# A change to a kernel

A Trainium2 kernel in raw Bass. Each change is traced through the code before it is run; then its result is given, and at the end why.

## The inputs

From the reference program:

~~~python
D_MODEL = 1024
BATCH = 1
SEQ = 512
DEPTH = 1
HEAD_DIM = 64
NA_HEADS = 8
NB_HEADS = 8
NB_KV_HEADS = 2
GRID_W = 64
NA_KH_MAX = 8
NA_KW = 16
WIN = 128
BLOCK = 128
ROPE_THETA = 10000.0
D_FF = 2816
EPS = 1e-6
WIDTH_A = NA_HEADS * HEAD_DIM
WIDTH_BQ = NB_HEADS * HEAD_DIM
WIDTH_BKV = NB_KV_HEADS * HEAD_DIM
D_IN = 3 * WIDTH_A + WIDTH_BQ + 2 * WIDTH_BKV + 2 * D_MODEL
SPLITS = (WIDTH_A, 2 * WIDTH_A, 3 * WIDTH_A,
          3 * WIDTH_A + WIDTH_BQ,
          3 * WIDTH_A + WIDTH_BQ + WIDTH_BKV,
          3 * WIDTH_A + WIDTH_BQ + 2 * WIDTH_BKV,
          3 * WIDTH_A + WIDTH_BQ + 2 * WIDTH_BKV + D_MODEL)
DEPTH_2 = 2
N_MIXERS = 2
CONV_K = 4
M_INNER = 2 * D_MODEL
M_HEADS = 4
M_DV = M_INNER // M_HEADS
M_DK = M_DV // 2
M_CHUNK = 64
R_WIDTH = 3 * D_MODEL // 2
R_BLOCKS = 8
R_BS = R_WIDTH // R_BLOCKS
LRU_C = 8.0
N_A = (DEPTH_2 + 1) // 2
N_B = DEPTH_2 // 2
_drawn_inputs = setup_inputs
def setup_inputs(seed=0):
    out = dict(first_inputs(seed))
    for name, value in second_inputs(seed + 1).items():
        if name != "x":
            out[name + "_2"] = value
    return out
def setup_inputs(seed=0):
    import zlib
    import numpy as np
    out = dict(_drawn_inputs(seed))
    spreads = {}
    factors = {'ffn1_norm': 3.975,
     'mix_norm': 8.0,
     'na_rpb': 5.038,
     'sink_logit': 8.0,
     'ffn2_norm': 4.755,
     'm_conv_b_2': 3.162,
     'm_b_i_2': 64.0,
     'm_skip_2': 3.59,
     'r_b_a_2': 55.734,
     'r_b_x_2': 29.102,
     'm_norm_w_2': 3.101}
    for name, (base, spread) in spreads.items():
        noise = np.random.default_rng([zlib.crc32(name.encode()), seed]).standard_normal(out[name].shape)
        drawn = base * np.exp(spread * noise) if base else spread * noise
        out[name] = __import__('jax').numpy.asarray(drawn.astype(out[name].dtype))
    for name, factor in factors.items():
        out[name] = (out[name] * factor).astype(out[name].dtype)
    return out
~~~

## The kernel

This version passes the check below. Parts that the changes do not touch are left out, as marked.

~~~python
import math
from contextlib import ExitStack, contextmanager
import concourse.bass as bass
from concourse import mybir
F32 = mybir.dt.float32
F32R = mybir.dt.float32r
ACT = mybir.ActivationFunctionType
ALU = mybir.AluOpType
AX_X = mybir.AxisListType.X
P = 128
T = 512
D = 1024
DC = D // P
UB = 8
# ... lines 15 to 20 left out
M_HEADS = 4
# ... lines 22 to 32 left out
U_PAIR = 8
# ... lines 34 to 39 left out
U_GATES = U_FFN2 + U_FFN
U_PAIR0 = U_GATES + 81
U_ROUT = U_PAIR0 + 4 * U_PAIR
# ... lines 43 to 51 left out
G_GATES = G_FFN2 + G_FFN
G_PAIR0 = G_GATES + 81
G_PAIR = 6
G_ROUT = G_PAIR0 + 4 * G_PAIR
# ... lines 56 to 59 left out
SW_AT = (0, 512, 896, 1152)
RX_BANKS = (0, 1, 3)
RG_BANKS = (4, 5, 6)
RR_BANKS = (7, 2, 0)
RI_BANKS = (1, 3, 4)
# ... lines 65 to 78 left out
V_PAIR = V_HEAD + M_HEADS * V_PER_HEAD
V_PER_PAIR = 24
V_ALL = V_PAIR + 4 * V_PER_PAIR
GATE_BLOCKS = [(0, 0), (1, 0), (0, 1), (1, 1), (2, 1), (1, 2), (2, 2)]
HALF_BLOCKS = [(1, 0), (1, 2)]
def mlstm_units():
    units = [("G",)] + [("X", 0, c) for c in range(4)] + [("O", 0, 0), ("O", 0, 1), ("O", 0, 3)]
    for h in range(M_HEADS):
# ... lines 87 to 90 left out
        else:
            units += [("V", h, 0), ("V", h, 1), ("O", h, 3)]
            if h < M_HEADS - 1:
                units += [("X", h + 1, 0), ("M", h - 1, 0), ("X", h + 1, 1), ("M", h - 1, 1)]
                units += [("Z", h, 0), ("M", h - 1, 2), ("Z", h, 1), ("Z", h, 2), ("Z", h, 3), ("M", h - 1, 3)]
            else:
                units += [("Z", h, c) for c in range(4)] + [("M", g, k) for g in (h - 1, h) for k in range(4)]
        if h < M_HEADS - 1:
            units += [("X", h + 1, 2), ("X", h + 1, 3), ("O", h + 1, 0), ("O", h + 1, 1)]
    return units
def mlstm_evictions():
    order = [("G",)] + [("X", 0, c) for c in range(4)] + [("O", 0, 0)]
    for h in range(M_HEADS):
        order += [("O", h, 1)]
        m = [("M", h - 1, j) for j in range(8)]
        if h == 0:
            order += [("O", 0, 3), ("O", 0, 2), ("X", 1, 0), ("X", 1, 1)] + [("Z", 0, c) for c in range(4)]
        elif h < M_HEADS - 1:
            order += [("O", h, 2), ("O", h, 3), ("X", h + 1, 0)] + m[0:2] + [("X", h + 1, 1)] + m[2:4]
            order += [("Z", h, 0)] + m[4:6] + [("Z", h, 1), ("Z", h, 2), ("Z", h, 3)] + m[6:8]
        else:
            order += [("O", h, 2), ("O", h, 3)] + [("Z", h, c) for c in range(4)] + m + [("M", h, j) for j in range(8)]
        if h < M_HEADS - 1:
# ... lines 114 to 121 left out
def evicted(*name):
    return G_GATES + M_EVICTS.index(name) + 3
def linear_bank(*name):
    return (G_GATES % 2, 1 - G_GATES % 2, 2)[M_LINEAR.index(name) % 3]
class Lin:
    def __init__(self, c, m=0, i=None):
        self.c, self.m, self.i = c, m, i
    def __add__(self, k):
        return Lin(self.c + k, self.m, self.i)
    def v(self, scale=1):
        return self.c * scale if self.i is None else self.i * (self.m * scale) + self.c * scale
    def half(self):
        return Lin(self.c // 2, self.m // 2, self.i)
    @property
    def slot(self):
        assert self.m % 2 == 0
        return self.c % 2
class Steps:
    def __init__(self, engine, sem):
        self.engine, self.sem, self.at = engine, sem, Lin(0)
# ... lines 142 to 153 left out
def build_program(nc, x_in, w_in, vec_in, bias_in, rope_in, maskb_in, ident_in, causal_in, out):
    ctx = ExitStack()
    with ctx:
        def sb(name, shape, dt=F32, scope=ctx):
            return scope.enter_context(nc.sbuf_tensor(name, shape, dt))
        def sem(name):
            return ctx.enter_context(nc.semaphore(name))
        vecs = sb("vecs", [P, V_ALL])
        ones_r = sb("ones_r", [P, P], F32R)
        ones = ones_r[:, :].bitcast(F32)
# ... lines 164 to 175 left out
        w_hi = sb("w_hi", [P, 2, UB * P], F32R)
        w_lo = sb("w_lo", [P, 2, UB * P], F32R)
# ... lines 178 to 219 left out
        with ExitStack() as s:
# ... lines 221 to 234 left out
            sw_lo = sb("sw_lo", [P, SW_AT[3]], F32R, s)
            sw_hi = sb("sw_hi", [P, SW_AT[3]], F32R, s)
            v_m = sb("v_m", [P, T], F32, s)
            v_hi = sb("v_hi", [P, 3, T], F32R, s)
            v_lo = sb("v_lo", [P, 3, T], F32R, s)
# ... lines 240 to 244 left out
            sw = sb("sw", [P, 1280], F32, s)
# ... lines 246 to 251 left out
            hsum_hi, hsum_lo = sw_lo[:, 0:T], sw_lo[:, T:2 * T]
            VAR_SPLIT = range(M_HEADS - 1)
# ... lines 254 to 256 left out
        with ExitStack() as s:
# ... lines 258 to 260 left out
            rc_hi = sb("rc_hi", [P, 3, T], F32R, s)
            rc_lo = sb("rc_lo", [P, 3, T], F32R, s)
# ... lines 263 to 275 left out
        banks = ctx.enter_context(nc.psum_tensor("banks", [P, 8, T], F32))
        bank = [banks[:, k, :] for k in range(8)]
# ... lines 278 to 287 left out
        unit_used = sem("unit_used")
        half_used = sem("half_used")
        bank_read = sem("bank_read")
# ... lines 291 to 349 left out
        v_m_ready = sem("v_m_ready")
# ... lines 351 to 354 left out
        sw_lo_ready = sem("sw_lo_ready")
        v_lo_ready = sem("v_lo_ready")
# ... lines 357 to 414 left out
        def scores_of(t):
            return banks[:, 4 + 2 * (t % 2):6 + 2 * (t % 2), 0:pair_keys(t)]
# ... lines 417 to 420 left out
        def _(sp):
# ... lines 422 to 435 left out
            for k, m in enumerate(DVE_LAST + POOL_LAST):
# ... lines 437 to 446 left out
        def _(pe):
            def product(o, pairs, n, last_of_unit=False, start=True, stop=True):
                ins = None
                for k, (b, hi, lo) in enumerate(pairs):
                    wh = w_hi[:, n.slot, b * P:(b + 1) * P]
                    wl = w_lo[:, n.slot, b * P:(b + 1) * P]
                    nc.tensor.matmul(o, wh, hi, start=start and k == 0, stop=False)
                    nc.tensor.matmul(o, wh, lo, start=False, stop=False)
                    ins = nc.tensor.matmul(o, wl, hi, start=False, stop=stop and k == len(pairs) - 1)
                if last_of_unit:
                    ins.then_inc(unit_used, 1)
                return ins
            def unit_ready(n):
                pe.wait_ge(lo_ready, (n + 1).v())
            def bank_free(g):
                pe.wait_ge(bank_read, (g + 1).v())
            def linear8(n, g, g_free=None):
                unit_ready(n)
                bank_free(g if g_free is None else g_free)
                product(bank[g.slot][:, :], [(k, u_hi[:, k, :], u_lo[:, k, :]) for k in range(8)], n, True)
            def held_unit(n, k, stat_at=None):
                unit_ready(n)
                for c in range(DC):
                    if c == stat_at:
                        norm_stat(0)
                    product(bank[HELD_BANKS[k]][:, :], [(c, u_hi[:, c, :], u_lo[:, c, :])], n, c == DC - 1,
                            start=c == 0, stop=c == DC - 1)
            def program_start():
                pe.wait_ge(consts, 1)
                for k in range(6):
                    nc.tensor.matmul(bank[7].rearrange("p (a b) -> p a b", a=4), ones[:, :],
                                     ones[:, :].unsqueeze(1).to_broadcast([P, 4, P]), start=True, stop=True)
                n, g = Lin(U_FFN1), Lin(G_FFN1)
                unit_ready(n)
                for k in range(DC):
                    pe.wait_ge(u_lo_ready, k + 1)
                    product(bank[HELD_BANKS[0]][:, :], [(k, u_hi[:, k, :], u_lo[:, k, :])], n, k == DC - 1,
# ... lines 484 to 489 left out
            def first_units(n, g, nu, q):
                def chunk(e, k):
                    product(bank[HELD_BANKS[e]][:, :], [(k, u_hi[:, k, :], u_lo[:, k, :])], n + e, k == DC - 1,
                            start=k == 0, stop=k == DC - 1)
                unit_ready(n)
# ... lines 495 to 498 left out
                unit_ready(n + 1)
# ... lines 500 to 509 left out
            def norm_stat(q):
                if q == 0:
                    pe.wait_ge(sq_added, 9)
                    pe.wait_ge(consts, 5)
                    nc.tensor.matmul(stat[:, :], ones[:, :], sumsq[:, :], start=True, stop=True).then_inc(stat_ready, 1)
                else:
                    pe.wait_ge(sums_lo_ready, min(q, 4))
                    nc.tensor.matmul(stat[:, :], ones_r[:, :], sums_hi, start=True, stop=False)
                    nc.tensor.matmul(stat[:, :], ones_r[:, :], sums_lo, start=False, stop=True).then_inc(stat_ready, 1)
            def ffn(f, q, nu, u0, g0):
# ... lines 520 to 527 left out
                with pe.Fori(0, DC // 2) as i:
                    for e in range(2):
                        n, g = Lin(u0 + 2 * F_CHUNKS + 3 * e, 6, i), Lin(g0 + 2 * F_CHUNKS + e, 2, i)
                        bank_free(g)
                        for part in range(3):
                            unit_ready(n + part)
                            for k in range(8 * part, min(8 * part + 8, F_CHUNKS)):
                                if e == 0 and (k % 8 == 0 or k >= F_CHUNKS - 3):
                                    pe.wait_ge(hid_lo_ready, F_CHUNKS * f + (k + 1 if k >= F_CHUNKS - 3 else min(k + 8, F_CHUNKS - 3)))
                                product(bank[g.slot][:, :], [(k - 8 * part, hid_hi[:, k, :], hid_lo[:, k, :])],
# ... lines 538 to 544 left out
            for t in range(4):
                ins = nc.tensor.matmul(stat[:, t:t + 1], rstd[0:1, t * P:(t + 1) * P], ones[0:1, 0:1], start=True, stop=True)
            ins.then_inc(rcol_ready, 1)
            for part in range(4):
                n = Lin(U_MIX + 8 + part)
                unit_ready(n)
                for t in range(4):
                    tok = slice(t * P, (t + 1) * P)
                    for c in range(2):
                        k = 2 * part + c
                        wh, wl = w_hi[:, n.slot, c * T:(c + 1) * T], w_lo[:, n.slot, c * T:(c + 1) * T]
# ... lines 556 to 558 left out
                ins.then_inc(unit_used, 1)
# ... lines 560 to 565 left out
            def branch_half(c, e, ks=range(4)):
                y_hi, y_lo = ((ya_hi, ya_lo), (yb_hi, yb_lo))[e]
                ins = product(bank[BRANCH_BANKS[c % 4] + e][:, :], [(4 * e + k, y_hi[:, k, :], y_lo[:, k, :]) for k in ks],
# ... lines 569 to 604 left out
            for t in range(N_PAIRS + 2):
# ... lines 606 to 625 left out
                if t < N_PAIRS:
# ... lines 627 to 629 left out
                    if t % 2 == 0:
                        unit_ready(n)
# ... lines 632 to 636 left out
                    product(o[:, :], [(k, u_hi[:, k, :], u_lo[:, k, :]) for k in ks], n, t % 2 == 1,
# ... lines 638 to 644 left out
                if t == N_PAIRS:
                    unit_ready(Lin(U_BR0))
# ... lines 647 to 649 left out
                if t == N_PAIRS + 1:
                    unit_ready(Lin(U_BR0 + 1))
# ... lines 652 to 660 left out
            for c in range(2, DC):
                unit_ready(Lin(U_BR0 + c))
                if c == 2:
                    pe.wait_ge(bank_read, G_BR0 + 2)
                    pe.wait_ge(prob_t_ready, N_PAIRS)
                if c >= 4:
                    pe.wait_ge(bank_read, G_BR0 + 2 * (c - 4) + 2 + 2)
                branch_half(c, 0)
                branch_half(c, 1)
            n = Lin(U_WOUT0)
            unit_ready(n)
            pe.wait_ge(bank_read, G_BR0 + 2 * 6 + 2 + 2)
            for k in range(DC):
                pe.wait_ge(merged_lo_ready, k + 1)
                product(bank[Lin(G_WOUT0).slot][:, :], [(k, merged_hi[:, k, :], merged_lo[:, k, :])], n, k == DC - 1,
                        start=k == 0, stop=k == DC - 1)
            for m in range(1, DC):
                n, g = Lin(U_WOUT0 + m), Lin(G_WOUT0 + m)
                unit_ready(n)
                bank_free(g)
                product(bank[g.slot][:, :], [(k, merged_hi[:, k, :], merged_lo[:, k, :]) for k in range(8)], n, True)
            ffn(1, 2, 2, U_FFN2, G_FFN2)
            def linear_free(*name):
                i = M_LINEAR.index(name)
                if i < 2:
                    pe.wait_ge(bank_read, G_GATES - 2 + i + 3)
                elif i > 2:
                    before = M_LINEAR[i - 3]
                    if before[0] in "QK":
                        pe.wait_ge(qk_read, 4 * before[1] + 2 * "QK".index(before[0]) + before[2] + 1)
                    else:
                        pe.wait_ge(bank_read, evicted(*before))
            def linear(*name):
                n = unit_of(*name)
                unit_ready(n)
                linear_free(*name)
                product(bank[linear_bank(*name)][:, :], [(k, u_hi[:, k, :], u_lo[:, k, :]) for k in range(DC)], n, True)
            def q_or_k(which, h):
                n = unit_of(which, h)
                unit_ready(n)
                for e in range(2):
                    linear_free(which, h, e)
                    for c in range(4):
                        if which == "Q" and e == 0:
                            pe.wait_ge(xc_lo_ready, 4 * h + c + 1)
                        product(bank[linear_bank(which, h, e)][:, :], [(4 * e + c, xch[:, c, :], xcl[:, c, :])],
                                n, e == 1 and c == 3, start=c == 0, stop=c == 3)
            def scores(h):
                if h == 0:
                    pe.wait_ge(rms_ready, 5)
                else:
                    pe.wait_ge(h_ready, 4 * h)
                    pe.wait_ge(m_rms, h)
                if h >= 2:
                    pe.wait_ge(bank_read, evicted("M", h - 2, 7))
                pe.wait_ge(qk_read, 4 * h + 4)
                for si in range(4):
                    o = bank[S_BANKS[si]][:, 0:T - si * P]
                    keys, queries = slice(si * P, (si + 1) * P), slice(si * P, T)
                    for e in range(2):
                        if si < 3:
                            nc.tensor.matmul(o, k_hi[:, e, keys], q_hi[:, e, queries], start=e == 0, stop=False)
                            nc.tensor.matmul(o, k_hi[:, e, keys], q_lo[:, e, queries], start=False, stop=False)
                            ins = nc.tensor.matmul(o, k_lo[:, e, keys], q_hi[:, e, queries], start=False, stop=e == 1)
                        else:
                            ins = nc.tensor.matmul(o, k_end[:, e, :], q_end[:, e, :], start=e == 0, stop=e == 1)
                    ins.then_inc(s_ready, 1)
            def values(h, part):
                n = unit_of("V", h, part)
                unit_ready(n)
                if part == 0:
                    pe.wait_ge(xm_lo_ready, 4 * h + 4)
                    if h == 0:
                        pe.wait_ge(a_col_ready, 1)
                for t in range(4):
                    tok = slice(t * P, (t + 1) * P)
                    if part == 0 and t > 0:
                        pe.wait_ge(sw_ready, 4 * h + t)
                    for c in range(2):
                        k = 2 * part + c
                        wh, wl = w_hi[:, n.slot, c * T:(c + 1) * T], w_lo[:, n.slot, c * T:(c + 1) * T]
                        o = bank[V_BANKS[t]][:, :]
                        nc.tensor.matmul(o, xm_hi[:, k, tok], wh, start=k == 0, stop=False)
                        nc.tensor.matmul(o, xm_lo[:, k, tok], wh, start=False, stop=False)
# ... lines 745 to 774 stand in the diff
                pe.wait_ge(hsum_lo_ready, split_sums(h) + 1)
                nc.tensor.matmul(bank[3][:, :], ones_r[:, :], hsum_hi, start=True, stop=False)
                nc.tensor.matmul(bank[3][:, :], ones_r[:, :], hsum_lo, start=False, stop=True).then_inc(m_stat, 1)
            def var_stat(h):
                if h in VAR_SPLIT:
                    pe.wait_ge(hsum_lo_ready, split_sums(h) + 2)
                    nc.tensor.matmul(bank[3][:, :], ones_r[:, :], hsum_hi, start=True, stop=False)
                    nc.tensor.matmul(bank[3][:, :], ones_r[:, :], hsum_lo, start=False, stop=True).then_inc(m_stat, 1)
                else:
                    pe.wait_ge(h_squared, 4 * h + 4)
                    nc.tensor.matmul(bank[3][:, :], ones[:, :], hsum[:, :], start=True, stop=True).then_inc(m_stat, 1)
            def project(h, k):
                n = unit_of("M", h, k)
                unit_ready(n)
                hi, lo = (yh, yl) if h < M_HEADS - 1 else (xch, xcl)
                for e in range(2):
                    j = 2 * k + e
                    if h < M_HEADS - 2:
                        if j < 4:
                            pe.wait_ge(v_m_ready, 4 * (h + 1) + 4)
                            pe.wait_ge(v_lo_ready, 3 * (h + 1) + 3)
                        else:
                            pe.wait_ge(h_ready, 4 * (h + 1) + j - 4 + 1)
                    elif h == M_HEADS - 2 and j < 4:
                        pe.wait_ge(h_ready, 4 * (h + 1) + j + 1)
                    else:
                        pe.wait_ge(bank_read, evicted("M", h, j - 4) if j >= 4 else evicted("M", h - 1, j + 4))
                    for c in range(4):
                        if j == 0:
                            pe.wait_ge(y_lo_ready, 4 * h + c + 1)
                        ins = product(bank[4 + j % 4][:, :], [(4 * e + c, hi[:, c, :], lo[:, c, :])], n, e == 1 and c == 3,
                                      start=c == 0, stop=c == 3)
                    if h == M_HEADS - 1 and e == 0:
                        ins.then_inc(half_used, 1)
            def linear_chunk(k, *name):
                product(bank[linear_bank(*name)][:, :], [(k, u_hi[:, k, :], u_lo[:, k, :])], unit_of(*name), k == DC - 1,
                        start=k == 0, stop=k == DC - 1)
            unit_ready(unit_of("G"))
            linear_free("G")
            for k in range(DC - 1):
                pe.wait_ge(u_lo_ready, DC * 3 + k + 1)
                linear_chunk(k, "G")
            unit_ready(unit_of("X", 0, 0))
            linear_free("X", 0, 0)
            linear_chunk(0, "X", 0, 0)
            pe.wait_ge(u_lo_ready, DC * 3 + DC)
            linear_chunk(DC - 1, "G")
            for k in range(1, DC):
                if k == 6:
                    pe.wait_ge(sq_added, 45)
                    pe.wait_ge(sums_lo_ready, 3)
                    for b in (3, 4):
                        if b == 3:
                            nc.tensor.matmul(bank[b][:, :], ones[:, :], sumsqb[:, :], start=True, stop=False)
                        nc.tensor.matmul(bank[b][:, :], ones_r[:, :], sums_hi, start=b == 4, stop=False)
                        nc.tensor.matmul(bank[b][:, :], ones_r[:, :], sums_lo, start=False, stop=True).then_inc(stat_ready, 1)
                linear_chunk(k, "X", 0, 0)
            for c in range(1, 4):
                linear("X", 0, c)
            for c in (0, 1, 3):
                linear("O", 0, c)
            for h in range(M_HEADS):
                q_or_k("Q", h)
                q_or_k("K", h)
                if h == 0:
                    pe.wait_ge(gates_dve, 1)
                    for t in range(4):
                        ins = nc.tensor.matmul(bank[7][:, 4 * t:4 * t + 4], g_rows[5][:, t * P:(t + 1) * P], ident[0:4, 0:4],
                                               start=True, stop=True)
                    ins.then_inc(gates_pe, 1)
                linear("O", h, 2)
                if h == 0:
                    linear("X", 1, 0)
                scores(h)
                values(h, 0)
                values(h, 1)
                if h > 0:
                    linear("O", h, 3)
                if h == 0:
                    linear("X", 1, 1)
                elif h < M_HEADS - 1:
                    linear("X", h + 1, 0)
                    project(h - 1, 0)
                    linear("X", h + 1, 1)
                    project(h - 1, 1)
                numerator(h)
                linear("Z", h, 0)
                if 0 < h < M_HEADS - 1:
                    project(h - 1, 2)
                if h > 0:
                    mean_stat(h)
                linear("Z", h, 1)
                if h == 0:
                    mean_stat(h)
                linear("Z", h, 2)
                if h > 0:
                    var_stat(h)
                linear("Z", h, 3)
                if 0 < h < M_HEADS - 1:
                    project(h - 1, 3)
                if h < M_HEADS - 1:
                    linear("X", h + 1, 2)
                    if h == 0:
                        var_stat(h)
                    linear("X", h + 1, 3)
                    linear("O", h + 1, 0)
                    linear("O", h + 1, 1)
                else:
                    for k in range(4):
                        project(h - 1, k)
                    for k in range(4):
                        project(h, k)
            def r_linear(p, k):
                n = Lin(U_PAIR0 + U_PAIR * p + k)
                o = bank[(RX_BANKS + RG_BANKS)[k]]
                unit_ready(n)
                if p > 0 and k < 3:
                    pe.wait_ge(rgates, 6 * (p - 1) + 3 + k)
                elif p > 0:
                    pe.wait_ge(rgates, 6 * p)
                    pe.wait_ge(bank_read, G_PAIR0 + G_PAIR * (p - 1) + k + 3)
                elif k >= 3:
                    pe.wait_ge(bank_read, evicted("M", M_HEADS - 1, k + 1))
                product(o[:, :], [(c, u_hi[:, c, :], u_lo[:, c, :]) for c in range(DC)], n, True)
            def r_first():
                def chunk(k, c):
                    product(bank[RX_BANKS[k]][:, :], [(c, u_hi[:, c, :], u_lo[:, c, :])], Lin(U_PAIR0 + k), c == DC - 1,
                            start=c == 0, stop=c == DC - 1)
                unit_ready(Lin(U_PAIR0))
                for c in range(DC - 2):
                    pe.wait_ge(u_lo_ready, DC * 4 + c + 1)
                    chunk(0, c)
                unit_ready(Lin(U_PAIR0 + 1))
                for c in range(4):
                    chunk(1, c)
                for c in range(DC - 2, DC):
                    pe.wait_ge(u_lo_ready, DC * 4 + c + 1)
                    chunk(0, c)
                for c in range(4, DC - 1):
                    chunk(1, c)
                norm_stat(5)
                chunk(1, DC - 1)
            for p in range(4):
                if p == 0:
                    r_first()
# ... lines 920 to 943 stand in the diff
                    unit_ready(n)
                    if part == 0:
                        if m < 2:
                            pe.wait_ge(bank_read, G_ROUT - 2 + m + 3)
                        else:
                            pe.wait_ge(rgates, 18 + m - 1)
                    for k in range(6):
                        if m == 0:
                            pe.wait_ge(ry_lo_ready, 6 * part + k + 1)
                        product(bank[ROUT_BANKS[m]][:, :], [(k, ry_hi[:, 6 * part + k, :], ry_lo[:, 6 * part + k, :])],
                                n, k == 5, start=part == 0 and k == 0, stop=(part == 1 or m in HALF_LAST) and k == 5)
            def last_tokens(m, h, ks=range(6)):
                n = Lin(U_ROUT + DC + m)
                unit_ready(n)
                tok = TOKENS[h]
                ins = product(bank[TOKEN_BANKS[h][m - HALF_LAST[0]]][:, tok], [(k, ry_hi[:, 6 + k, tok], ry_lo[:, 6 + k, tok]) for k in ks],
                              n, start=0 in ks, stop=5 in ks)
                if 5 in ks:
                    ins.then_inc(tokens_done, 1)
            def last_stat(h):
                pe.wait_ge(tokens_summed, h + 1)
                for t, b in enumerate(STAT_LAST[h]):
                    nc.tensor.matmul(bank[b][:, 0:1], sumsq[:, (2 * h + t) * P:(2 * h + t + 1) * P], ones[:, 0:1], start=True, stop=False)
                pe.wait_ge(tokens_squared, 2 * h + 2)
                for t, b in enumerate(STAT_LAST[h]):
                    ins = nc.tensor.matmul(bank[b][:, 0:1], sq[:, 1, (2 * h + t) * P:(2 * h + t + 1) * P], ones[:, 0:1],
                                           start=False, stop=True)
                ins.then_inc(stat_ready, 1)
            def last_gain(h, b):
                pe.wait_ge(rstd_ready, 7 + h)
                for t in range(2):
                    ins = nc.tensor.matmul(bank[b][:, t * P:(t + 1) * P], rstd_last[:, 2 * h + t:2 * h + t + 1].to_broadcast([P, P]),
                                           ident[:, :], start=True, stop=True)
                ins.then_inc(rcol_ready, 1)
            pe.wait_ge(part_added, 2)
            last_tokens(6, 0)
            pe.wait_ge(bank_read, G_ROUT + 1 + 3)
            last_tokens(6, 1, range(3))
            last_tokens(7, 0)
            pe.wait_ge(bank_read, G_ROUT + 5 + 3)
            last_tokens(6, 1, range(3, 5))
            last_stat(0)
            last_tokens(6, 1, range(5, 6))
            last_tokens(7, 1, range(2))
            last_gain(0, GAIN_LAST[0])
            last_tokens(7, 1, range(2, 6))
            last_stat(1)
            last_gain(1, GAIN_LAST[1])
            last_gain(1, GAIN_LAST[2])
        @block.scalar
        def _(act):
            load_x(act, 0)
            act.dma_start(vecs[:, :], vec_in).then_inc(vec_loaded, 16)
            def split_raw(n):
                act.wait_ge(raw_loaded[n.slot], (n.half() + 1).v(16))
                if n.i is not None or n.c >= 2:
                    act.wait_ge(unit_used, (n + (-1)).v())
                nc.scalar.activation(w_hi[:, n.slot, :], w_raw[:, n.slot, :], ACT.Copy).then_inc(hi_ready, 1)
            def norm_chunk(q, m, nu, gcol):
                act.wait_ge(sq_added, m.v() + 9 * q if m.i is not None else 9 * q + m.c)
                if nu is not None:
                    col = vecs[:, bass.ds(m.v() + gcol, 1)] if m.i is not None else vecs[:, gcol + m.c:gcol + m.c + 1]
                    nc.scalar.activation(at_chunk(u_hi, m), at_chunk(x, m), ACT.Copy, scale=col).then_inc(u_hi_ready, 1)
                nc.scalar.activation(sq[:, m.slot:m.slot + 1, :], at_chunk(x, m), ACT.Square).then_inc(sq_ready, 1)
            def at_chunk(t, m):
                return t[:, bass.ds(m.v(), 1), :] if m.i is not None else t[:, m.c:m.c + 1, :]
            def sums_high(added):
                act.wait_ge(sq_added, added)
                nc.scalar.activation(sums_hi, sumsq[:, :], ACT.Copy).then_inc(sums_hi_ready, 1)
            def norm_rms(q):
                act.wait_ge(stat_ready, q + 1)
                nc.scalar.activation(rms[:, :], stat[:, :], ACT.Sqrt, bias=eps[:, 0:1], scale=1.0 / D).then_inc(rms_ready, 1)
            def double_chunk(m):
                act.wait_ge(sq_added, 27 + m.v(2))
                nc.scalar.activation(at_chunk(u_hi, m), at_chunk(x, m), ACT.Copy, scale=gg[:, bass.ds(m.v(), 1)]).then_inc(u_hi_ready, 1)
                nc.scalar.activation(sq[:, m.slot:m.slot + 1, :], at_chunk(x, m), ACT.Square, scale=EPS ** 0.5).then_inc(sq_ready, 1)
                nc.scalar.activation(sqb[:, m.slot:m.slot + 1, :], at_chunk(x, m), ACT.Square,
                                     scale=vecs[:, bass.ds(m.v() + V_FINAL, 1)]).then_inc(sq_ready, 1)
            def ffn(f, q, q_next, nu_next, gcol, u0, g0):
                def gate_silu(i):
# ... lines 1024 to 1094 left out
            for k in range(5):
                split_raw(Lin(U_MIX + 14 + k))
                act.wait_ge(unit_used, U_MIX + 12 + k + 1)
# ... lines 1098 to 1112 left out
            for t in range(N_PAIRS + 2):
                if t >= 6 and t % 4 == 2:
                    attended_hi(t // 4 - 1)
                if t >= 2:
# ... lines 1117 to 1124 left out
                    src = bank[2][:, :].rearrange("p (e k) -> p e k", e=2) if kind == "a" else banks[:, 1:3, 0:nk]
# ... lines 1126 to 1162 left out
            def x_hi(h, c):
                act.wait_ge(bank_read, evicted("X", h, c))
                if h > 0:
                    act.wait_ge(unit_used, unit_of("V", h - 1, 1).c + 1)
# ... lines 1167 to 1172 left out
            def q_or_k(which, h):
                act.wait_ge(unit_used, unit_of(which, h).c + 1)
# ... lines 1175 to 1179 left out
            def weights_exp(h):
# ... lines 1181 to 1186 left out
                for si in range(4):
                    a = a_col[:, si, h:h + 1]
                    ins = nc.scalar.activation(sw[:, SW_AT[si]:SW_AT[si] + P], nmask[:, si * P:(si + 1) * P], ACT.Exp, bias=a)
                    if si < 3:
                        ins = nc.scalar.activation(sw[:, SW_AT[si] + P:SW_AT[si] + T - si * P], nm[:, h % 2, (si + 1) * P:T], ACT.Exp, bias=a)
                    ins.then_inc(w_exp, 1)
            def o_sigmoid(h, c):
                act.wait_ge(bank_read, evicted("O", h, c))
                nc.scalar.activation(o_sig[:, c, :], o_sig[:, c, :], ACT.Sigmoid).then_inc(o_ready, 1)
            def z_silu(h, c):
                act.wait_ge(bank_read, evicted("Z", h, c))
                nc.scalar.activation(z_act[:, c, :], z_act[:, c, :], ACT.Silu).then_inc(z_ready, 1)
            def v_copies(h):
                act.wait_ge(unit_used, unit_of("V", h, 1).c + 1)
                for t in range(4):
                    dst = v_hi[:, t, :] if t < 3 else v_m[:, :]
                    nc.scalar.activation(dst, bank[V_BANKS[t]][:, :], ACT.Copy).then_inc(v_m_ready, 1)
            def weights_hi(h):
                act.wait_ge(s_ready, 4 * h + 4)
                for si in range(3):
                    act.wait_ge(sw_ready, 4 * h + si + 1)
                    part = slice(SW_AT[si], SW_AT[si + 1])
                    nc.scalar.activation(sw_hi[:, part], sw[:, part], ACT.Copy).then_inc(sw_hi_ready, 1)
# ... lines 1210 to 1227 left out
            def y_hi(h, c):
                act.wait_ge(y_ready, 4 * h + c + 1)
                dst = yh if h < M_HEADS - 1 else xch
# ... lines 1231 to 1312 left out
            for h in range(1, M_HEADS - 1):
# ... lines 1314 to 1317 left out
                hi("M", h - 1, 0)
# ... lines 1319 to 1321 left out
                hi("M", h - 1, 1)
# ... lines 1323 to 1325 left out
                hi("M", h - 1, 2)
# ... lines 1327 to 1336 left out
                hi("M", h - 1, 3)
# ... lines 1338 to 1343 left out
            h = M_HEADS - 1
# ... lines 1345 to 1358 left out
            hi("M", h - 1, 0)
            z_silu(h, 2)
            hi("M", h - 1, 1)
            z_silu(h, 3)
            hi("M", h - 1, 2)
            y_hi(h, 0)
            hi("M", h - 1, 3)
            y_hi(h, 1)
            y_hi(h, 2)
            hi("M", h, 0)
            y_hi(h, 3)
            hi("M", h, 1)
            for m in range(DC):
                if m in (1, 3):
                    hi("M", h, m // 2 + 2)
                elif m in (5, 6):
                    split_raw(Lin(U_PAIR0 + m - 5))
                act.wait_ge(bank_read, evicted("M", h, m))
                norm_chunk(5, Lin(m), 4, V_LN1)
            def r_hi(p, k):
                split_raw(Lin(U_PAIR0 + U_PAIR * p + k))
            def rc_hi_part(p, c):
                act.wait_ge(rconv_ready, 3 * p + c + 1)
                nc.scalar.activation(rc_hi[:, c, :], rc[:, c, :], ACT.Copy).then_inc(rc_hi_ready, 1)
            def r_gate(p):
                act.wait_ge(unit_used, U_PAIR0 + U_PAIR * p + 7)
                for c in range(3):
                    nc.scalar.activation(rgate[:, p % 2, c, :], bank[RR_BANKS[c]][:, :], ACT.Sigmoid,
                                         bias=vecs[:, V_PAIR + V_PER_PAIR * p + 15 + c:V_PAIR + V_PER_PAIR * p + 16 + c]).then_inc(rgates, 1)
            def i_gate(p):
                act.wait_ge(unit_used, U_PAIR0 + U_PAIR * p + 8)
                if p > 0:
                    act.wait_ge(h_scanned, 3 * p)
                for c in range(3):
                    nc.scalar.activation(igate[:, c, :], bank[RI_BANKS[c]][:, :], ACT.Sigmoid,
                                         bias=vecs[:, V_PAIR + V_PER_PAIR * p + 18 + c:V_PAIR + V_PER_PAIR * p + 19 + c]).then_inc(rgates, 1)
            def g_silu(p, c):
                act.wait_ge(bank_read, G_PAIR0 + G_PAIR * p + 3 + c + 3)
# ... lines 1397 to 1484 left out
            for h in range(2):
                for k, m in enumerate(HALF_LAST):
# ... lines 1487 to 1490 left out
                sums = banks[:, STAT_LAST[h][0]:STAT_LAST[h][1] + 1, 0:1].rearrange("p a b -> p (a b)")
# ... lines 1492 to 1496 left out
        def _(dve):
            step = Steps(dve, vec_step)
            nc.vector.memset(ones[:, :], 1.0).then_inc(consts, 1)
# ... lines 1500 to 1505 left out
            def at_chunk(t, m):
                return t[:, bass.ds(m.v(), 1), :] if m.i is not None else t[:, m.c:m.c + 1, :]
            def split_lo(n):
                dve.wait_ge(hi_ready, (n + 1).v())
                nc.vector.tensor_tensor(w_lo[:, n.slot, :], w_raw[:, n.slot, :], w_hi[:, n.slot, :].bitcast(F32), ALU.subtract)\
# ... lines 1511 to 1513 left out
            def unit_done(n):
                dve.wait_ge(unit_used, (n + 1).v())
            def scaled(dst, g, b=None):
                return nc.vector.tensor_tensor(dst, bank[g.slot if b is None else b][:, :], rstd[:, :], ALU.mult)
            def u_lo_chunk(nu, m, gcol, g=None):
                dve.wait_ge(u_hi_ready, m.v() + 8 * nu + 1 if m.i is not None else 8 * nu + m.c + 1)
                g = vecs if g is None else g
                col = g[:, bass.ds(m.v() + gcol, 1)] if m.i is not None else g[:, gcol + m.c:gcol + m.c + 1]
# ... lines 1522 to 1530 left out
            def add_to_x(m, g, factor, b=None):
                nc.vector.scalar_tensor_tensor(at_chunk(x, m), bank[g.slot if b is None else b][:, :].unsqueeze(1), factor, at_chunk(x, m),
                                               ALU.mult, ALU.add).then_inc(bank_read, 1)
            def ffn(f, q, nu_next, gcol, u0, g0, g_next=None):
# ... lines 1535 to 1539 left out
                def held(i, split, gate_ahead=False):
                    unit_done(Lin(u0 + 2 * i))
                    scaled(gate[:, :], None, HELD_BANKS[2 * i]).then_inc(bank_read, 1)
                    if split is not None:
# ... lines 1544 to 1744 left out
            def x_conv(h, c):
                dve.wait_ge(bank_read, evicted("X", h, c))
# ... lines 1747 to 1759 left out
            def weights(h):
                for si in range(4):
                    dve.wait_ge(w_exp, 4 * h + si + 1)
                    dve.wait_ge(s_ready, 4 * h + si + 1)
                    part = sw[:, SW_AT[si]:SW_AT[si] + T - si * P]
                    nc.vector.tensor_tensor(part, bank[S_BANKS[si]][:, 0:T - si * P], part, ALU.mult).then_inc(sw_ready, 1)
# ... lines 1766 to 1771 left out
            def weights_lo(h):
                for si in range(3):
                    dve.wait_ge(sw_hi_ready, 3 * h + si + 1)
                    part = slice(SW_AT[si], SW_AT[si + 1])
                    lo_part(sw_lo[:, part], sw[:, part], sw_hi[:, part]).then_inc(sw_lo_ready, 1)
            def values_lo(h):
                for t in range(3):
                    dve.wait_ge(v_m_ready, 4 * h + t + 1)
                    lo_part(v_lo[:, t, :], bank[V_BANKS[t]][:, :], v_hi[:, t, :]).then_inc(v_lo_ready, 1)
# ... lines 1781 to 1813 left out
            def y_lo(h, c):
                dve.wait_ge(y_hi_ready, 4 * h + c + 1)
                dst, top = (yl, yh) if h < M_HEADS - 1 else (xcl, xch)
                lo_part(dst[:, c, :], hh[:, c, :], top[:, c, :]).then_inc(y_lo_ready, 1)
            def half_add(h, j):
                evict(nc.vector.scalar_tensor_tensor(x[:, j, :], bank[4 + j % 4][:, :], 1.0, x[:, j, :], ALU.mult, ALU.add), "M", h, j)
            def m_add(h, j):
                unit_done(unit_of("M", h, j // 2))
# ... lines 1822 to 1838 left out
            dve.wait_ge(bank_read, evicted("G"))
# ... lines 1840 to 1961 left out
            for h in range(1, M_HEADS - 1):
# ... lines 1963 to 1966 left out
                lo("M", h - 1, 0)
# ... lines 1968 to 1971 left out
                lo("M", h - 1, 1)
# ... lines 1973 to 1979 left out
                lo("M", h - 1, 2)
# ... lines 1981 to 1996 left out
                lo("M", h - 1, 3)
# ... lines 1998 to 2004 left out
            h = M_HEADS - 1
# ... lines 2006 to 2020 left out
            lo("M", h - 1, 0)
            head_rstd(h)
            z_evict(h, 3)
            lo("M", h - 1, 1)
# ... lines 2025 to 2027 left out
            lo("M", h - 1, 2)
# ... lines 2029 to 2031 left out
            lo("M", h - 1, 3)
# ... lines 2033 to 2037 left out
            lo("M", h, 0)
# ... lines 2039 to 2043 left out
            lo("M", h, 1)
            for j in range(DC):
# ... lines 2046 to 2048 left out
                else:
                    m_add(h, j)
                    if j < 4:
                        lo("M", h, j // 2 + 2)
                    elif j == 5:
                        split_lo(Lin(U_PAIR0))
                if j == 6:
                    split_lo(Lin(U_PAIR0 + 1))
# ... lines 2057 to 2060 left out
            def r_lo(p, k):
                split_lo(Lin(U_PAIR0 + U_PAIR * p + k))
            def x_part(p, c):
                unit_done(Lin(U_PAIR0 + U_PAIR * p + c))
                nc.vector.tensor_tensor(xr[:, c, 3:T + 3], bank[RX_BANKS[c]][:, :], rstd[:, :], ALU.mult).then_inc(bank_read, 1)
            def x_conv_part(p, c):
                if p > 0:
                    dve.wait_ge(ix_ready, 3 * (p - 1) + c + 1)
                dve.wait_ge(bank_read, G_PAIR0 + G_PAIR * p + c + 3)
# ... lines 2070 to 2072 left out
            def rc_lo_part(p, c):
                dve.wait_ge(rc_hi_ready, 3 * p + c + 1)
                lo_part(rc_lo[:, c, :], rc[:, c, :], rc_hi[:, c, :]).then_inc(rc_lo_ready, 1)
            def g_scaled(p, c):
                unit_done(Lin(U_PAIR0 + U_PAIR * p + 3 + c))
# ... lines 2078 to 2213 left out
        def _(pool):
# ... lines 2215 to 2247 left out
            for m in range(DC):
                for k, (total, part) in enumerate(((sumsq, sq), (sumsqb, sqb))):
# ... lines 2250 to 2272 left out
            for h in range(M_HEADS):
                if h < M_HEADS - 1:
# ... lines 2275 to 2287 left out
                if h < M_HEADS - 1:
# ... lines 2289 to 2300 left out
            pool.wait_ge(m_stat, 2 * M_HEADS)
# ... lines 2302 to 2322 left out
def blocks(w, pairs):
    import numpy as np
    u = np.zeros((P, UB * P), np.float32)
    for k, (r, c) in enumerate(pairs):
# ... lines 2327 to 2331 left out
def weight_stream(a):
# ... lines 2333 to 2348 left out
    for part in range(4):
# ... lines 2350 to 2382 left out
    for p in range(4):
# ... lines 2384 to 2386 left out
        for wg in (a["r_w_a_2"][0], a["r_w_x_2"][0]):
# ... lines 2388 to 2390 left out
            units.append(blocks(pair, GATE_BLOCKS))
    for part in range(2):
# ... lines 2393 to 2398 left out
def vectors(a):
# ... lines 2400 to 2410 left out
    for h in range(M_HEADS):
        col, part = V_HEAD + h * V_PER_HEAD, slice(h * M_DV, (h + 1) * M_DV)
# ... lines 2413 to 2418 left out
    for p in range(4):
        col, part = V_PAIR + p * V_PER_PAIR, slice(p * 3 * P, (p + 1) * 3 * P)
# ... lines 2421 to 2423 left out
        for k, name in enumerate(("r_conv_b_2", "r_b_a_2", "r_b_x_2", "r_lam_2")):
            put(col + 12 + 3 * k, a[name][0, part])
    return v
def neighbourhood_bias(rpb):
    import numpy as np
    out = np.full((8, P, 3, 256), -1e30, np.float32)
    for kind, j in enumerate((0, 1, 3)):
# ... lines 2431 to 2449 left out
    return rope.astype(np.float32), mask, np.eye(P, dtype=np.float32), np.where(k >= q, 0, far).astype(np.float32)
# ... lines 2451 to 2469 left out
~~~

## The check

Each version is built for the chip and then run in the instruction-level simulator with its race detector on. The run must end, and the outputs must be finite and agree with the reference within bounds. A version can fail by a data race, a semaphore race, a deadlock, NaN or inf, wrong values, a read of memory that it has not written, or a refusal by the build. The simulator fills memory that was never written with NaN and refuses most reads of bytes that still belong to an earlier tile. The race detector takes semaphore waits and drains, with what follows from them, as order. Queue order serves between TensorE's matmuls and transposes, except in the row-tile case below; on another engine it does not order a compute instruction's write after an earlier compute instruction's read, whatever the distance. It also counts as data races, when nothing orders them, two engines on one PSUM bank and 32-partition quadrant, reads included; two matmuls from different row tiles of one tiling mode into one bank and quadrant; and two Pool instructions in which different Q7 cores both read or both write the same 16 partitions, the cores being counted from each operand's start partition. A wait on an engine's compute instruction covers its earlier compute instructions. Most reads of SBUF or PSUM bytes last written under another tensor's name are refused, padding included.

## Change 1, to the kernel above

~~~diff
--- before.py
+++ after.py
@@ -745,30 +745,34 @@
                         ins = nc.tensor.matmul(o, xm_hi[:, k, tok], wl, start=False, stop=k == 3)
                 ins.then_inc(unit_used, 1)
             def numerator(h):
+                def last_keys(b, w):
+                    nc.tensor.matmul(bank[b][:, 3 * P:T], w, sw[:, SW_AT[3]:SW_AT[3] + P], start=True, stop=False)
+                def last_values(cs):
+                    for c in cs:
+                        if 0 < h < M_HEADS - 1:
+                            pe.wait_ge(bank_read, evicted("M", h - 1, c))
+                        last_keys(4 + c, v_m[:, c * P:(c + 1) * P])
+                at_once = range(2) if 0 < h < M_HEADS - 1 else range(4)
                 pe.wait_ge(sw_ready, 4 * h + 4)
-                for si in range(4):
+                last_keys(3, ones[:, :])
+                pe.wait_ge(v_m_ready, 4 * h + 4)
+                last_values(at_once)
+                for si in range(3):
                     o, part = bank[3][:, si * P:T], slice(SW_AT[si], SW_AT[si] + T - si * P)
-                    if si < 3:
-                        pe.wait_ge(sw_lo_ready, 3 * h + si + 1)
-                        nc.tensor.matmul(o, ones_r[:, :], sw_hi[:, part], start=si == 0, stop=False)
-                        nc.tensor.matmul(o, ones_r[:, :], sw_lo[:, part], start=False, stop=False)
-                    else:
-                        ins = nc.tensor.matmul(o, ones[:, :], sw[:, part], start=False, stop=True)
+                    pe.wait_ge(sw_lo_ready, 3 * h + si + 1)
+                    nc.tensor.matmul(o, ones_r[:, :], sw_hi[:, part], start=False, stop=False)
+                    ins = nc.tensor.matmul(o, ones_r[:, :], sw_lo[:, part], start=False, stop=si == 2)
                 ins.then_inc(den_ready, 1)
-                pe.wait_ge(v_m_ready, 4 * h + 4)
                 pe.wait_ge(v_lo_ready, 3 * h + 3)
                 for c in range(4):
-                    if 0 < h < M_HEADS - 1:
-                        pe.wait_ge(bank_read, evicted("M", h - 1, c))
+                    if c == 2 and 2 not in at_once:
+                        last_values(range(2, 4))
                     dv = slice(c * P, (c + 1) * P)
-                    for si in range(4):
+                    for si in range(3):
                         o, part = bank[4 + c][:, si * P:T], slice(SW_AT[si], SW_AT[si] + T - si * P)
-                        if si < 3:
-                            nc.tensor.matmul(o, v_hi[:, si, dv], sw_hi[:, part], start=si == 0, stop=False)
-                            nc.tensor.matmul(o, v_hi[:, si, dv], sw_lo[:, part], start=False, stop=False)
-                            nc.tensor.matmul(o, v_lo[:, si, dv], sw_hi[:, part], start=False, stop=False)
-                        else:
-                            ins = nc.tensor.matmul(o, v_m[:, dv], sw[:, part], start=False, stop=True)
+                        nc.tensor.matmul(o, v_hi[:, si, dv], sw_hi[:, part], start=False, stop=False)
+                        nc.tensor.matmul(o, v_hi[:, si, dv], sw_lo[:, part], start=False, stop=False)
+                        ins = nc.tensor.matmul(o, v_lo[:, si, dv], sw_hi[:, part], start=False, stop=si == 2)
                     ins.then_inc(num_ready, 1)
             def mean_stat(h):
                 pe.wait_ge(den_squared, h + 1)
@@ -920,24 +924,29 @@
                 for k in range(2 if p == 0 else 0, 6):
                     r_linear(p, k)
                 pe.wait_ge(rc_lo_ready, 3 * p + 3)
-                for k in range(2):
-                    n = Lin(U_PAIR0 + U_PAIR * p + 6 + k)
-                    unit_ready(n)
-                    o = [bank[b][:, :] for b in (RR_BANKS, RI_BANKS)[k]]
-                    full = [[(s, rc_hi[:, ci, :], rc_lo[:, ci, :]) for s, (ci, co) in enumerate(GATE_BLOCKS)
-                             if co == c and (ci, co) not in HALF_BLOCKS] for c in range(3)]
-                    product(o[0], full[0], n, stop=False)
-                    product(o[1], full[1], n)
-                    if k == 1:
-                        pe.wait_ge(bank_read, G_PAIR0 + G_PAIR * p + 3 + 3)
-                    product(o[2], full[2], n, stop=False)
-                    for w, moving in ((w_hi, rc_hi), (w_hi, rc_lo), (w_lo, rc_hi)):
+                r, i = (Lin(U_PAIR0 + U_PAIR * p + 6 + k) for k in range(2))
+                r_out, i_out = ([bank[b][:, :] for b in banks] for banks in (RR_BANKS, RI_BANKS))
+                full = [[(s, rc_hi[:, ci, :], rc_lo[:, ci, :]) for s, (ci, co) in enumerate(GATE_BLOCKS)
+                         if co == c and (ci, co) not in HALF_BLOCKS] for c in range(3)]
+                def half_blocks(o, n, first):
+                    for k, (w, moving) in enumerate(((w_hi, rc_hi), (w_hi, rc_lo), (w_lo, rc_hi))):
                         for ci, co in HALF_BLOCKS:
                             s = GATE_BLOCKS.index((ci, co))
                             half = slice(HD, P) if co == 2 else slice(0, HD)
                             ins = nc.tensor.matmul(o[co], w[half, n.slot, s * P:(s + 1) * P], moving[half, ci, :],
-                                                   start=False, stop=w is w_lo)
-                    ins.then_inc(unit_used, 1)
+                                                   start=first and k == 0, stop=not first and k == 2)
+                    return ins
+                unit_ready(r)
+                product(r_out[0], full[0], r, stop=False)
+                product(r_out[1], full[1], r)
+                product(r_out[2], full[2], r, stop=False)
+                half_blocks(r_out, r, False).then_inc(unit_used, 1)
+                unit_ready(i)
+                pe.wait_ge(bank_read, G_PAIR0 + G_PAIR * p + 3 + 3)
+                half_blocks(i_out, i, True)
+                product(i_out[0], full[0], i, start=False)
+                product(i_out[1], full[1], i)
+                product(i_out[2], full[2], i, True, start=False)
             for part in range(2):
                 for m in range(DC if part == 0 else HALF_LAST[0]):
                     n = Lin(U_ROUT + DC * part + m)
~~~

### Trace

1. Hunks in the diff's order.
 - `numerator`: a new helper `last_keys` opens a bank's group with the si=3 product, `start=True`, on columns 384:512 only. A new helper `last_values` does this for banks 4+c from `v_m`. `at_once` is 2 banks for h=1,2 and 4 banks for h=0,3.
 - `numerator`: the `v_m_ready` wait moves ahead of the denominator. The si=0..2 products all become `start=False`. The increments of `den_ready` and `num_ready` move to the last si=2 matmul. The `v_lo_ready` wait stays after the denominator.
 - Pair gates: the r unit and the i unit are unrolled. The r unit keeps its order. The i unit runs the half blocks first (`start=True` at k=0), then the full blocks with `start=False` on banks 1 and 4. The `bank_read` wait moves to the front of the i unit.

2. Flags of the denominator in bank 3. `last_keys(3, ones[:, :])` writes columns 384:512 with `start=True`. Could columns 0:384 then accumulate onto old data? The Trainium skill's PSUM page states that a first matmul clears the written-bits of the whole 2 KiB bank over the quadrants it writes, and M=128 here covers all four. The si=0 matmul with `start=False` on 0:512 therefore overwrites 0:384 and adds on 384:512. The si=1 matmul (128:512) and the si=2 matmul (256:512) then add. The sum is the old one in another order. Mixing F32 and F32R in one group already occurs in the `sumsqb` / `sums_hi` group of bank 3.

3. Operands of the new first products. `sw[:, SW_AT[3]:SW_AT[3] + P]` is columns 1152:1280 of `sw`, which has 1280 columns. It is written by `weights` at si=3, and `pe.wait_ge(sw_ready, 4 * h + 4)` precedes the read. `v_m` is written by the fourth copy of `v_copies`, and `pe.wait_ge(v_m_ready, 4 * h + 4)` precedes that read. Both reads are ordered after their writes.

4. Now the writes into banks 4..7. The old code waited for both `v_m_ready` 4h+4 and `v_lo_ready` 3h+3 before its first matmul into bank 4+c. The new `last_values(at_once)` stands after `v_m_ready` only. What else reads those banks? `values_lo` on the Vector engine does `lo_part(v_lo[:, t, :], bank[V_BANKS[t]][:, :], v_hi[:, t, :]).then_inc(v_lo_ready, 1)` for t=0..2, so it reads PSUM and not an SBUF copy.

5. The definition of `V_BANKS` is left out, so its place must come from the printed lines. `linear_bank` uses banks 0, 1 and 2. The old denominator wrote bank 3 before either V wait, right after `sw_ready` 4h+4, so in passing code bank 3 was not a V bank still being read. `project` writes `bank[4 + j % 4]`, and for h < 2 and j < 4 it first waits `v_m_ready` 4(h+1)+4 and `v_lo_ready` 3(h+1)+3. Those are waits for readers of the next head's value banks. `values` writes four different banks at t=0..3, while the linear outputs that surround it rotate through 0, 1 and 2. The value banks are therefore 4..7 in some order, and `values_lo` reads three of them.

6. Trip h=1 (h=2 alike). Before `numerator(1)` the program runs `project(0, 0)`, whose j=0 waits `v_lo_ready` 6, which is exactly 3·1+3. So `values_lo(1)` is complete before `last_values(range(2))`. Inside it, `pe.wait_ge(bank_read, evicted("M", 0, c))` for c=0,1 covers the projection outputs in banks 4 and 5. Banks 6 and 7 are opened later, at c==2, behind the same kind of wait. For the middle heads the order holds.

7. Trip h=0. `0 < h < M_HEADS - 1` is false, so `at_once` is range(4) and there is no `bank_read` wait. The sequence is `values(0, 0)`, `values(0, 1)`, `linear("X", 1, 1)`, then `numerator(0)`: wait `sw_ready` 4, one matmul to bank 3, wait `v_m_ready` 4, four matmuls into banks 4, 5, 6 and 7. Is `values_lo(0)` done by then? Its t=2 read only starts once `v_m_ready` is 3 and ends with `v_lo_ready` 3, which TensorE waits for later, after the denominator.

8. Could another wait cover it? `sw_ready` 4 comes from `weights(0)`. `values(0, 0)` itself needs `sw_ready` up to 3 before it writes t=3, and `values_lo(0)` needs `v_m_ready`, which `v_copies` raises only after `unit_used` of `("V", 0, 1)`. The `weights` loop therefore comes before `values_lo` on the Vector engine, and its count says nothing of the later reads. `linear("X", 1, 1)` waits in `linear_free` for the linear three places before, in PE order K(0,1), hence `qk_read` 4; that precedes `scores(0)`. The `unit_ready` of X(1,1) is a weight split (`lo_ready`). Where it sits relative to `values_lo(0)` in the Vector queue is not printed, and the edge that the old code relied on was the explicit `v_lo_ready` wait. h=3 gives a second check.

9. Trip h=3. The order is `values(3, 0)`, `values(3, 1)`, `linear("O", 3, 3)`, `numerator(3)`. The linear three before O(3,3) is K(3,0), so the wait is again `qk_read`. No `project` runs before `numerator(3)`; `project(2, k)` follows it. `at_once` is range(4) again, behind `v_m_ready` 16 alone, with `v_lo_ready` 12 waited for only after the denominator. The same hole is present here.

10. What meets: TensorE writes columns 384:512 of banks 4..7 while the Vector engine subtracts `v_hi` from whole banks, three of which are those. The PSUM page calls any two engines on one bank and quadrant at once a collision, even at other columns. It is also a write after an unfinished read: if the matmul lands first, `v_lo` of columns 384:512 becomes a product minus `v_hi`. ScalarE's last copy releases TensorE and Vector work together, so overlap is likely.

11. Gates, briefly. For i, `half_blocks(i_out, i, True)` starts bank 1 from rows 0:64 and bank 4 from rows 64:128, M=128 each, so different row tiles hit different banks. `full[0]` is block (0,0) and `full[2]` is (2,2), both added with `start=False`; `full[1]` starts bank 3 afresh. Bank 4 was read by `g_scaled(p, 0)`, and the moved `bank_read` wait precedes its first write. No signal lay between the old and new places of that wait, so no cycle arises. `unit_used` is raised once per unit.

12. Weighing: the has_written reordering and the gate reordering hold. The early opening of banks 4..7 for heads 0 and 3 is not ordered after `values_lo`'s PSUM reads, because the `v_lo_ready` wait now comes after the write. The race detector should report this at head 0, ahead of any comparison of values; wrong numbers would be only the consequence.

Verdict before the run: it fails with a data race (chance of passing: 5 in 100).

### Result

The version failed with a data race.

~~~text
PsumBankConflict: PSUM bank conflict (core 0): PE WRITE(banks) and the earlier DVE READ(banks) both use PSUM bank 4, partitions 0-31, and nothing orders them: the earlier instruction is DVE instruction #744 and engine PE is only synchronized with DVE instructions through #739.
Prior Instruction I-9513 : DVE TensorTensor wait:S[v_m_ready]>=2 out=[dt.float32r@v_lo_set+512:[[1536, 128], [1, 512]]] in=[dt.float32@banks_set+2048:[[4096, 128], [1, 512]], dt.float32@v_hi_set+512:[[1536, 128], [1, 512]]] op=AluOpType.subtract  update:S[v_lo_ready]++1
Current Instruction I-3111 :  PE Matmult wait:S[v_m_ready]>=4 out=[dt.float32@banks_set+2432:[[4096, 128], [1, 128]]] in=[dt.float32@sw_set+1152:[[1280, 128], [1, 128]], dt.float32@v_m_set:[[512, 128], [1, 128]]] start_tensor_calc=True stop_tensor_calc=False tile_size=(128, 128) tile_position=(0, 0) 
~~~

## Trying a fix

Steps 7 to 10 found it: at head 0 `last_values(range(4))` follows only `v_m_ready` 4. PE's Matmult I-3111 writes bank 4, columns 384:512, unordered after DVE #744, the `values_lo` read for t=1 whose `v_lo_ready` increment PE has not awaited; PE knows DVE only through #739. Head 3 has the same hole.

~~~diff
--- before.py
+++ after.py
@@ -753,9 +753,10 @@
                             pe.wait_ge(bank_read, evicted("M", h - 1, c))
                         last_keys(4 + c, v_m[:, c * P:(c + 1) * P])
-                at_once = range(2) if 0 < h < M_HEADS - 1 else range(4)
+                at_once = range(2 if 0 < h < M_HEADS - 1 else 0)
                 pe.wait_ge(sw_ready, 4 * h + 4)
                 last_keys(3, ones[:, :])
-                pe.wait_ge(v_m_ready, 4 * h + 4)
-                last_values(at_once)
+                if at_once:
+                    pe.wait_ge(v_m_ready, 4 * h + 4)
+                    last_values(at_once)
                 for si in range(3):
                     o, part = bank[3][:, si * P:T], slice(SW_AT[si], SW_AT[si] + T - si * P)
@@ -764,7 +765,11 @@
                     ins = nc.tensor.matmul(o, ones_r[:, :], sw_lo[:, part], start=False, stop=si == 2)
                 ins.then_inc(den_ready, 1)
+                if not at_once:
+                    pe.wait_ge(v_m_ready, 4 * h + 4)
                 pe.wait_ge(v_lo_ready, 3 * h + 3)
+                if not at_once:
+                    last_values(range(4))
                 for c in range(4):
-                    if c == 2 and 2 not in at_once:
+                    if c == 2 and at_once:
                         last_values(range(2, 4))
                     dv = slice(c * P, (c + 1) * P)
~~~

Heads 0 and 3 now open banks 4..7 after both value waits, in the old wait order, so no new cycle arises there. Heads 1 and 2 keep their early opening, which `project(h - 1, 0)` already orders after `values_lo`. Every bank still gets one `start=True` product first. What remains is the middle heads' earlier `bank_read` wait and the reordered gates, which this run has not reached; both look sound. Chance of passing: 86 in 100.

The patched version stopped with an error in the simulator.

~~~text
RuntimeError: I-3111: start=False matmul into banks accumulates into some of its elements and overwrites others (their has_written bits differ): an earlier matmul of the group wrote a different footprint
~~~

### A second try, on top of the first

The bank conflict is gone, so its cause was right; the first try left another fault that it hid. I-3111 used to be the first bank 4 product, the matmul after `last_keys(3, ones[:, :])`. At head 0 it is now the denominator's si=0 `sw_hi` product, `start=False` on columns 0:512. The opener set written-bits on 384:512 only, so I-3111 adds there and overwrites 0:384; the simulator refuses that mix, which steps 2 and 12 allowed. Banks 4..7 repeat it. The change's `start=True` on 384:512 is the fault. One repair is a full-width opener that still needs no low part: the si=0 hi-by-hi product, behind `sw_hi_ready` 3h+1. The si=3 product follows at once, and both loops skip the product already issued.

~~~diff
--- before.py
+++ after.py
@@ -746,14 +746,16 @@
                 ins.then_inc(unit_used, 1)
             def numerator(h):
-                def last_keys(b, w):
-                    nc.tensor.matmul(bank[b][:, 3 * P:T], w, sw[:, SW_AT[3]:SW_AT[3] + P], start=True, stop=False)
+                def last_keys(b, w0, w):
+                    nc.tensor.matmul(bank[b][:, :], w0, sw_hi[:, 0:T], start=True, stop=False)
+                    nc.tensor.matmul(bank[b][:, 3 * P:T], w, sw[:, SW_AT[3]:SW_AT[3] + P], start=False, stop=False)
                 def last_values(cs):
                     for c in cs:
                         if 0 < h < M_HEADS - 1:
                             pe.wait_ge(bank_read, evicted("M", h - 1, c))
-                        last_keys(4 + c, v_m[:, c * P:(c + 1) * P])
+                        last_keys(4 + c, v_hi[:, 0, c * P:(c + 1) * P], v_m[:, c * P:(c + 1) * P])
                 at_once = range(2 if 0 < h < M_HEADS - 1 else 0)
                 pe.wait_ge(sw_ready, 4 * h + 4)
-                last_keys(3, ones[:, :])
+                pe.wait_ge(sw_hi_ready, 3 * h + 1)
+                last_keys(3, ones_r[:, :], ones[:, :])
                 if at_once:
                     pe.wait_ge(v_m_ready, 4 * h + 4)
@@ -762,5 +764,6 @@
                     o, part = bank[3][:, si * P:T], slice(SW_AT[si], SW_AT[si] + T - si * P)
                     pe.wait_ge(sw_lo_ready, 3 * h + si + 1)
-                    nc.tensor.matmul(o, ones_r[:, :], sw_hi[:, part], start=False, stop=False)
+                    if si > 0:
+                        nc.tensor.matmul(o, ones_r[:, :], sw_hi[:, part], start=False, stop=False)
                     ins = nc.tensor.matmul(o, ones_r[:, :], sw_lo[:, part], start=False, stop=si == 2)
                 ins.then_inc(den_ready, 1)
@@ -776,5 +779,6 @@
                     for si in range(3):
                         o, part = bank[4 + c][:, si * P:T], slice(SW_AT[si], SW_AT[si] + T - si * P)
-                        nc.tensor.matmul(o, v_hi[:, si, dv], sw_hi[:, part], start=False, stop=False)
+                        if si > 0:
+                            nc.tensor.matmul(o, v_hi[:, si, dv], sw_hi[:, part], start=False, stop=False)
                         nc.tensor.matmul(o, v_hi[:, si, dv], sw_lo[:, part], start=False, stop=False)
                         ins = nc.tensor.matmul(o, v_lo[:, si, dv], sw_hi[:, part], start=False, stop=si == 2)
~~~

Each bank is opened across all 512 columns, and every later footprint lies inside it, so no product mixes adding with overwriting. The terms stay the same, each once. The new `sw_hi_ready` wait is already implied by `sw_lo_ready` 3h+1, which PE awaited anyway, so it closes no cycle; `v_hi` is covered by `v_m_ready`. The gates' half-block openers span full banks too. Unreached code for the middle heads and the gates is the remaining risk. Chance of passing: 88 in 100.

The patched version passed the check.

The first try's run stopped in the denominator of head 0, before any write of `numerator` to banks 4 to 7. It therefore did not yet show that the bank conflict was gone, as the second try said; the passing run does. The passing run confirms both orders in the simulator, all heads and the untouched gate hunk included, though not that hunk alone; the patched version was not run on a chip. The patch cures the bank conflict and gives each group a full-width opener. It gives up opening banks 4 to 7 ahead of the denominator at heads 0 and 3, and the si=3 product now comes second, behind `sw_hi_ready`.

## Why change 1 failed

The race falls under the Trainium skill's PSUM page and the checker: TensorE and VectorE may not use one bank and quadrant at once, even at different columns, so a semaphore must separate them. `v_m_ready` counts ScalarE's copies and says nothing of the Vector subtraction. Before the change, `pe.wait_ge(v_lo_ready, 3 * h + 3)` stood ahead of every write of `numerator` to banks 4 to 7. A chip could be harmed too: the page reports error 1004 and wrong reads on overlap, and a matmul landing first would change columns that `v_lo` still needs.

The second fault falls under a rule of the simulator: for matmuls issued as in this kernel, it refuses a `start=False` matmul that adds to some of its elements and overwrites others. By the page a chip decides this element by element, so the sum of step 2 would come out there. For this fault the second try therefore only meets the simulator's rule; what a chip needed was the first try's order between the Vector reads and the TensorE writes. The old code met the rule because its si=0 product opened all 512 columns and each later product stayed inside them.

The trace in hindsight. The forecast was right. Steps 4 and 7 decided it.

Step 5 is false in "right after `sw_ready` 4h+4": the old first denominator matmul also waited `sw_lo_ready` 3h+1, a Vector signal. Its conclusion on the unprinted `V_BANKS` was thus a guess. The message confirms only bank 4, for t=1.

Step 10 is false in "ScalarE's last copy releases TensorE and Vector work together": `values_lo` needs `v_m_ready` 1, 2 and 3, TensorE needs 4.

Step 8 rested partly on the unprinted `M_LINEAR` and Vector order; the message settles head 0. Step 9's fault at head 3 is likely but was never reported by a run, and the patched version waits there too.

Step 12 is false, as far as this check goes, in "the has_written reordering and the gate reordering hold": the first try's run refused the first of the two, the si=0 product of step 2 over a bank opened on 384:512 only. The gate reordering of step 11 remains in the patched version, which passed.

To carry over. When a matmul into a PSUM bank is moved earlier, list every engine that still reads that bank and check that the new write is ordered after each reader's last read, by a wait on that reader or on something that itself follows the read. A wait on one reader does not by itself cover another that reads the same bank. When the move changes which matmul opens a group, check also that no later `start=False` product covers both columns that the group has already written and columns that it has not, since this simulator refused that mix here.
